# A change to a kernel

A Trainium2 kernel in raw Bass. Each change is traced through the code before it is run; then its result is given, and at the end why.

## The inputs

From the reference program:

~~~python
D_MODEL = 1024
BATCH = 1
SEQ = 256
DEPTH = 1
GRID_W = 64
CTX_LEN = 256
MLA_HEADS = 8
MLA_Q_RANK = 256
MLA_KV_RANK = 256
MLA_NOPE = 64
MLA_ROPE = 32
MLA_V = 64
MLA_SCALE = (MLA_NOPE + MLA_ROPE) ** -0.5
Q_BLOCK = 128
RET_HEADS = 4
RET_DK = 128
RET_DV = 128
RET_CHUNK = 128
D_FF = 2816
CONV_WIDTH = 3
ROPE_BASE = 10000.0
EPS = 1e-6
MLA_WIDTH = MLA_HEADS * MLA_V
RET_WIDTH = RET_HEADS * RET_DV
MIX_WIDTH = MLA_WIDTH + RET_WIDTH
IN_SIZES = (MLA_Q_RANK, MLA_KV_RANK, MLA_ROPE, RET_HEADS * RET_DK, RET_HEADS * RET_DK, RET_WIDTH, RET_WIDTH)
IN_SPLITS = tuple(int(v) for v in np.cumsum(IN_SIZES)[:-1])
IN_COLS = int(sum(IN_SIZES))
DEPTH_2 = 2
N_A_LAYERS = DEPTH_2 // 2
N_B_LAYERS = DEPTH_2 - N_A_LAYERS
CHUNK = 128
GMLP_WIDTH = 2 * D_MODEL
GMLP_GROUPS = 16
GMLP_GROUP_DIM = GMLP_WIDTH // GMLP_GROUPS
N_HEADS = 16
HEAD_DIM = D_MODEL // N_HEADS
FFN_HIDDEN = -(-8 * D_MODEL // (3 * 256)) * 256
_drawn_inputs = setup_inputs
def setup_inputs(seed=0):
    out = dict(first_inputs(seed))
    for name, value in second_inputs(seed + 1).items():
        if name != "x":
            out[name + "_2"] = value
    return out
def setup_inputs(seed=0):
    import zlib
    import numpy as np
    out = dict(_drawn_inputs(seed))
    spreads = {}
    factors = {'g_norm1': 8.0,
     'g_q': 8.0,
     'w_uq': 2.672,
     'g_kv': 8.0,
     'g_ret': 8.0,
     'g_norm2': 8.0,
     'conv_b': 8.0,
     'g_final': 2.728,
     'ada_b_2': 2.688,
     'pre_mix_g_2': 3.007,
     'post_ffn_g_2': 2.966,
     'a_b_in_2': 64.0,
     'a_ln_g_2': 56.347,
     'a_ln_b_2': 64.0,
     'kv_ada_b_2': 8.0,
     'kv_norm_g_2': 4.241,
     'k_norm_g_2': 8.0,
     'b_q_norm_g_2': 7.738,
     'post_mix_g_2': 5.688,
     'a_b_s_2': 7.993}
    for name, (base, spread) in spreads.items():
        noise = np.random.default_rng([zlib.crc32(name.encode()), seed]).standard_normal(out[name].shape)
        drawn = base * np.exp(spread * noise) if base else spread * noise
        out[name] = __import__('jax').numpy.asarray(drawn.astype(out[name].dtype))
    for name, factor in factors.items():
        out[name] = (out[name] * factor).astype(out[name].dtype)
    return out
~~~

## The kernel

This version passes the check below. Parts that the changes do not touch are left out, as marked.

~~~python
from contextlib import ExitStack
import numpy as np
import concourse.bass as bass
from concourse import mybir
ALU = mybir.AluOpType
ACT = mybir.ActivationFunctionType
AX = mybir.AxisListType
F32 = mybir.dt.float32
F32R = mybir.dt.float32r
P = 128
TOK = 256
NT = TOK // P
# ... lines 13 to 16 left out
MLA_H, NOPE, ROPE, MLA_V = 8, 64, 32, 64
QK = NOPE + ROPE
# ... lines 19 to 21 left out
NFF = FF // P
# ... lines 23 to 25 left out
FH, FD = 16, 64
FA = FD + 2
NEG = -1.0e30
# ... lines 29 to 35 stand in the diff
for _name, _w in CONST_PARTS:
    CONST_AT[_name] = CONST_W
    CONST_W += _w
def shape_constants():
    p = np.arange(P)
    tok = np.arange(TOK)
    c = np.zeros((P, CONST_W), np.float32)
    def put(name, value):
        c[:, CONST_AT[name]:CONST_AT[name] + value.shape[1]] = value
    put("ident", np.eye(P, dtype=np.float32))
# ... lines 46 to 52 stand in the diff
        put(name, f(ang).astype(np.float32).reshape(NT, P, RDK // 2).transpose(1, 0, 2).reshape(P, -1))
    half = ROPE // 2
    inv = (np.float32(10000.0) ** (-np.arange(0, half, 2, dtype=np.float32) / np.float32(half))).astype(np.float32)
    pos = np.stack([tok // GRID_W, tok % GRID_W], 1).astype(np.float32)
    ang = (pos[:, :, None] * inv[None, None, :]).astype(np.float32)
    for name, f in (("cos_m", np.cos), ("sin_m", np.sin)):
        put(name, f(ang).astype(np.float32).reshape(NT, P, half).transpose(1, 0, 2).reshape(P, -1))
    key = (np.arange(NT)[:, None] * P + p[None, :])
    put("diff", (tok[None, None, :] - key[:, :, None]).astype(np.float32).transpose(1, 0, 2).reshape(P, -1))
# ... lines 62 to 77 left out
EVACS = 22
# ... lines 79 to 134 left out
def build(nc, a, out):
    ctx = ExitStack()
    with ctx:
        def sb(name, shape, dt=F32):
            return ctx.enter_context(nc.sbuf_tensor(name, shape, dt))
        def sem(name):
            return ctx.enter_context(nc.semaphore(name))
        con = sb("con", [P, CONST_AT["diff"]])
        col = sb("col", [P, 3 * P])
        raw = sb("raw", [P, RAW, UNIT])
        wh = sb("wh", [P, 2, UNIT], F32R)
        wl = sb("wl", [P, 2, UNIT], F32R)
        au = sb("au", [P, 2, UNIT])
        acc = sb("acc", [P, UNIT])
        x = sb("x", [P, NT, D])
        gate = sb("gate", [P, 2, D])
        postg = sb("postg", [P, D])
        hraw = sb("hraw", [P, 2, HALF])
        eps = sb("eps", [P, 1])
        junk = hraw[:, :, :].rearrange("p a c -> p (a c)")
        cs = sb("cs", [P, 24])
        cs4 = sb("cs4", [P, KD, 4], F32R)
        cs0 = sb("cs0", [P, 4])
        modf = sb("modf", [P, 2, 16, 2])
        mod = sb("mod", [P, 10, 2, KD])
        ss = sb("ss", [P, 128])
        ms = sb("ms", [P, 128])
        rt = sb("rt", [P, 128])
        rs = sb("rs", [P, 128])
        lg = sb("lg", [P, 4, 8])
        bns = sb("bns", [P, 8, 6])
        bna = sb("bna", [P, 8, 2])
        nmax = sb("nmax", [P, 32])
        psumr = sb("psumr", [P, 32])
        prec = sb("prec", [P, 32])
        credit = sb("credit", [P, 16])
        f_rows = sb("f_rows", [FH, TOK])
        bf = sb("bf", [P, FH])
        gq = sb("gq", [P, 2, FD])
# ... lines 174 to 179 stand in the diff
        h_area = sb("h_area", [P, 16 * KB // 4])
        r_at = nc.sbuf_base + (-nc.sbuf_base) % 32
        r_area = sb("r_area", [P, 64 * KB // 4])
# ... lines 183 to 205 left out
        kt_m = in_r("kt_m", 0, [QK, MLA_H, 2 * TOK])
        qt_m = in_r("qt_m", 16, [QK, MLA_H, TOK])
        v_m = in_r("v_m", 24, [P, 4, MLA_H, MLA_V])
# ... lines 209 to 211 left out
        qk_st = in_h("qk_st", 0, [P, 2, MLA_H, QK])
        prob = in_h("prob", 8, [P, 2, HALF])
        prob_t = in_h("prob_t", 12, [P, 2, HALF])
# ... lines 215 to 233 left out
        kt_f = in_r("kt_f", 0, [FA, FH, TOK])
        qt_f = in_r("qt_f", 16, [FA, FH, TOK])
# ... lines 236 to 239 left out
        ka = in_h("ka", 0, [P, NT, FH, FA])
        ksq = in_r("ksq", 0, [P, NT, D])
        q_st = in_r("q_st", 48, [P, NT, D])
        qa = in_h("qa", 0, [P, NT, FH, FA])
        qsq = in_r("qsq", 40, [P, NT, D])
        prob_f = in_h("prob_f", 0, [P, 2, 384])
        prob_ft = in_h("prob_ft", 3, [P, 2, 384])
        sg = in_r("sg", 56, [P, NT, D])
        o_f = in_r("o_f", 40, [P, NT, D])
        ps = ctx.enter_context(nc.psum_tensor("ps", [P, 8, HALF], F32))
        def const(name):
            at = CONST_AT[name]
# ... lines 252 to 258 stand in the diff
        sin_m = const("sin_m").rearrange("p (t a c) -> p t a c", t=NT, a=2)
        def column(name, first=0, k=0):
            at = COL[(name, first)] + k
            return col[:, at:at + 1]
# ... lines 263 to 268 stand in the diff
            shape[at] = n
            return ap.broadcast_to(tuple(shape))
        in_c = sem("in_c")
# ... lines 272 to 320 left out
        evac = sem("evac")
# ... lines 322 to 339 left out
        kt_ready = sem("kt_ready")
        score = sem("score")
        max_ready = sem("max_ready")
# ... lines 343 to 348 stand in the diff
        rt_evac = sem("rt_evac")
        arg_ready = sem("arg_ready")
        mask_exp = sem("mask_exp")
# ... lines 352 to 384 left out
        ft_evac = sem("ft_evac")
        fs_done = sem("fs_done")
        fm_ready = sem("fm_ready")
# ... lines 388 to 393 stand in the diff
        def k_major(w, k0, k1, c0, c1):
            return w[k0 * P:k1 * P, c0:c1].rearrange("(k p) n -> p k n", p=P)
# ... lines 396 to 403 left out
        units.append(k_major(a["w_uq"][0], 0, 2, 0, MLA_H * QK))
# ... lines 405 to 423 left out
        units.append(k_major(a["kv_w_2"], 0, KD, 2048, 2048 + FH))
# ... lines 425 to 434 left out
        for g in range(10):
            if g < 3:
                w, bias, c0 = a["w_ada"][0], a["b_ada"][0], g * 2048
            elif g < 6:
                w, bias, c0 = a["ada_w_2"][0], a["ada_b_2"][0], (g - 3) * 2048
            elif g == 6:
                w, bias, c0 = a["kv_ada_w_2"], a["kv_ada_b_2"], 0
            else:
                w, bias, c0 = a["ada_w_2"][1], a["ada_b_2"][1], (g - 7) * 2048
# ... lines 444 to 447 left out
        def _(dve):
            steps = [0]
            def link(ins):
                steps[0] += 1
                ins.then_inc(dve_step, 1)
                dve.wait_ge(dve_step, steps[0])
# ... lines 454 to 459 left out
            def ada_part(v):
                g, k = v // 8, v % 8
                dve.wait_ge(au_loaded[v % 2], 16 * (v // 2 - 2))
                at = (16 if g > 2 else 0) + k
                if k == 0:
                    dve.wait_ge(acc_biased, 16 * g)
                else:
                    dve.wait_ge(acc_step, v - 8)
                nc.vector.scalar_tensor_tensor(acc[:, :], au[:, v % 2, :], cs[:, at:at + 1], acc[:, :],
                                               ALU.mult, ALU.add).then_inc(acc_step, 1)
                taken.append(("a", v))
# ... lines 471 to 578 left out
            nc.vector.memset(nmax[:, :], 0.0).then_inc(hid_dve, CREDIT)
# ... lines 580 to 633 left out
            def rope_m(xv, t, h, first, buf):
                c, s = cos_m[:, t], sin_m[:, t]
                if h > 1:
                    c, s = bcast(c, 1, h), bcast(s, 1, h)
# ... lines 638 to 642 left out
                link(nc.vector.tensor_tensor(w[3], x2, c, ALU.mult))
                nc.vector.tensor_tensor(x1, w[0], w[1], ALU.subtract)
                return nc.vector.tensor_tensor(x2, w[2], w[3], ALU.add)
            rope_buf = rtmp.rearrange("p (j h a c) -> p j h a c", j=4, h=MLA_H, a=2)
            dve.wait_ge(in_const, 16)
            for t in range(NT):
                xv = kpe[:, t, :].rearrange("p (a c) -> p a c", a=2)
                ins = rope_m(xv, t, 1, False, rope_buf[:, :, 0])
                if t == 0:
                    link(ins)
# ... lines 653 to 657 left out
            for t in range(NT):
                dve.wait_ge(q_evac, 2 * t + 2)
                xv = qk_st[:, t, :, NOPE:QK].rearrange("p h (a c) -> p h a c", a=2)
                ins = rope_m(xv, t, MLA_H, False, rope_buf)
# ... lines 662 to 664 left out
            for t in range(4):
                for half in range(2):
                    dve.wait_ge(kv_proj, 2 * t + half + 1)
                    src = ps[:, 4 + 2 * (t % 2) + half, :].rearrange("p (h c) -> p h c", h=4)
                    dve.wait_ge(k_evac, 2 * t + half + 1)
                    nc.vector.tensor_copy(v_m[:, t, 4 * half:4 * half + 4, :], src[:, :, NOPE:]).then_inc(v_evac, 1)
# ... lines 671 to 686 stand in the diff
            link(nc.vector.reciprocal(prec[:, 0:16], psumr[:, 0:16]))
            dve.wait_ge(pv_done, 2 * MLA_H)
            for t in range(NT):
                nc.vector.tensor_tensor(o[:, t, 0:HALF].rearrange("p (h c) -> p h c", h=MLA_H),
                                        ps[:, t, :].rearrange("p (h c) -> p h c", h=MLA_H),
                                        bcast(prec[:, t:16:2], 2, MLA_V), ALU.mult)
# ... lines 693 to 695 left out
            link(nc.vector.tensor_scalar(lg[:, 2, :], lg[:, 1, :], -float(TOK), None, ALU.mult))
            dve.wait_ge(diff_loaded, 16)
            for h in range(RH):
                link(nc.vector.tensor_scalar(mask[:, h, 0:2, :], d2, lg[:, 1, 4 + h:5 + h], None, ALU.mult))
                nc.vector.scalar_tensor_tensor(mask[:, h, 0:2, :], d2, lg[:, 0, h:h + 1], mask[:, h, 0:2, :],
                                               ALU.mult, ALU.min).then_inc(arg_ready, 1)
            for h in range(RH):
                dve.wait_ge(mask_ready, h + 1)
                for half in range(2):
# ... lines 705 to 707 left out
                    bank = 4 + 2 * (h % 2) + half
                    nc.vector.tensor_tensor(pr[:, h % 2, 2 * half:2 * half + 2, :],
                                            ps[:, bank, :].rearrange("p (k t) -> p k t", k=2),
# ... lines 711 to 715 left out
            link(ins)
            for j in range(NT * RH):
                ins = nc.vector.bn_aggr(bna[:, j, :], bns[:, j, :])
            link(ins)
            rstd(R_RET, 1.0, bna[:, :, 1])
            for t in range(NT):
# ... lines 722 to 726 left out
                link(ins)
# ... lines 728 to 745 left out
            def conv(pp, c, i=None):
                more = 0 if i is None else 4 * i
                dve.wait_ge(conv_base, 2 * (pp + 1) + 2 * more)
                bank = 4 + pp % 4
# ... lines 750 to 820 left out
            for b in range(4):
                part = vg[:, :, b * HALF:(b + 1) * HALF]
                for j, op in ((4 + 2 * b, ALU.mult), (5 + 2 * b, ALU.add)):
                    dve.wait_ge(bc_loaded[j % 4], 16 * (j // 4 + 1))
                    nc.vector.tensor_tensor(part, part, bcast(bc[:, j % 4, :], 1, NT), op).then_inc(affine, 1)
# ... lines 826 to 828 left out
            for q in range(4):
                dve.wait_ge(ws_turned, q + 1)
                nc.vector.tensor_tensor(wst[:, 4 * q:4 * q + 4, :], ps[:, q, :].rearrange("p (g t) -> p g t", g=4),
                                        bcast(tri, 1, 4), ALU.mult).then_inc(wst_ready, 1)
            for b, (before, after) in enumerate((((62, 63), ()), ((64, 65), (66, 67)), ((68, 69), (70, 71)),
# ... lines 834 to 841 left out
                for q in range(2):
                    bias = bcast(bc[:, nb % 4, :].rearrange("p (g t) -> p g t", g=4)[:, 2 * q:2 * q + 2, :], 2, NT)
# ... lines 844 to 879 left out
            for t in range(NT):
                c = R_AT[R_KH] + t * FH
                nc.vector.tensor_tensor(ka[:, t, :, 0:FD], k_st[:, t, :].rearrange("p (h c) -> p h c", h=FH),
                                        bcast(rs[:, c:c + FH], 2, FD), ALU.mult).then_inc(k_scaled, 1)
# ... lines 884 to 889 left out
            link(nc.vector.tensor_tensor(z, ps[:, 4, TOK:TOK + 32].rearrange("p (t h) -> p t h", t=NT),
                                         bcast(bf[:, :], 1, NT), ALU.add))
# ... lines 892 to 895 left out
            link(nc.vector.tensor_tensor(gq[:, 0, :], gq[:, 0, :], gq[:, 1, :], ALU.mult))
            link(nc.vector.tensor_scalar(gq[:, 0, :], gq[:, 0, :], FD ** -0.5, None, ALU.mult))
# ... lines 898 to 902 left out
            link(nc.vector.tensor_copy(dcum[:, :, :], ps[:, 5, 0:32].rearrange("p (t h) -> p t h", t=NT)))
# ... lines 904 to 916 left out
            for t in range(NT):
                c = R_AT[R_QH] + t * FH
                to = qa[:, t, :, 0:FD]
                link(nc.vector.tensor_tensor(to, q_st[:, t, :].rearrange("p (h c) -> p h c", h=FH),
                                             bcast(rs[:, c:c + FH], 2, FD), ALU.mult))
                nc.vector.tensor_tensor(to, to, bcast(gq[:, 0, :], 1, FH), ALU.mult)
            nc.vector.memset(qa[:, :, :, FD + 1:FD + 2], 1.0)
            nc.vector.tensor_copy(qa[:, :, :, FD], dcum[:, :, :]).then_inc(qa_ready, 1)
            take(WO)
            turned_heads(qt_f, 8)
# ... lines 927 to 957 stand in the diff
            evac_low(N_FOX, hl, hh, (2, 3))
            take(WO + 3)
# ... lines 960 to 965 left out
        def _(act):
            def hi_part(u, i=None):
# ... lines 968 to 974 left out
                nc.scalar.activation(wh[:, s % 2, 0:n], raw[:, u % RAW, 0:n], ACT.Copy).then_inc(hi_done, 1)
            def front_high(u):
# ... lines 977 to 981 left out
                nc.scalar.activation(wh[:, s % 2, 0:D], raw[:, u % RAW, 0:D], ACT.Copy).then_inc(hi_first, 1)
                nc.scalar.activation(wh[:, s % 2, D:], raw[:, u % RAW, D:], ACT.Copy).then_inc(hi_done, 1)
            def squares(r, pieces, sqj=junk, first=0):
                for j, src in enumerate(pieces, first):
# ... lines 986 to 989 left out
                    nc.scalar.activation(sqj[:, 0:n], src, ACT.Square, accum_out=ss[:, c:c + 1]).then_inc(sq_done, 1)
# ... lines 991 to 994 left out
            def row_root(r, t, split=False):
                c = R_AT[r]
                if not split:
                    act.wait_ge(sq_done, SQ_BASE[r] + t + 1)
                    nc.scalar.activation(rt[:, c + t:c + t + 1], ss[:, c + t:c + t + 1], ACT.Sqrt, scale=1.0 / D,
                                         bias=eps[:, :]).then_inc(rt_ready, 1)
                else:
                    act.wait_ge(sq_done, SQ_BASE[r] + 3)
                    nc.scalar.activation(rt[:, c + 2:c + 3], ss[:, c + 1:c + 2], ACT.Identity, scale=1.0 / D,
                                         bias=eps[:, :]).then_inc(beta_ready, 1)
                    links[0] += 1
                    act.wait_ge(beta_ready, links[0])
                    nc.scalar.activation(rt[:, c + 1:c + 2], ss[:, c + 2:c + 3], ACT.Sqrt, scale=1.0 / D,
                                         bias=rt[:, c + 2:c + 3]).then_inc(rt_ready, 1)
# ... lines 1009 to 1030 left out
            def evac_high(n, hi, pairs):
                for j in pairs:
# ... lines 1033 to 1040 left out
                    nc.scalar.activation(hi[:, k, :], hraw[:, 0, at:at + TOK], ACT.Copy).then_inc(t_hi, 1)
                    act.wait_ge(d_raw, 4 * n + j + 1)
                    nc.scalar.activation(hi[:, k + 1, :], hraw[:, 1, at:at + TOK], ACT.Copy).then_inc(t_hi, 1)
            def mod1_high(i):
# ... lines 1045 to 1048 left out
                nc.scalar.activation(wh[:, i % 2, :], mod1_w[k], ACT.Copy).then_inc(m_hi, 1)
# ... lines 1050 to 1059 left out
            nc.scalar.activation(cs0[:, 0:2], cs[:, 0:16:8], ACT.Copy).then_inc(cs_ready, 1)
# ... lines 1061 to 1076 left out
            for q in range(2, 4):
                nc.scalar.activation(m1[0:4, q * HALF:(q + 1) * HALF], ps[0:4, q, :], ACT.Copy).then_inc(m1_act, 1)
# ... lines 1079 to 1082 left out
            def take_evac(out_, src, fn=ACT.Copy):
                nc.scalar.activation(out_, src, fn).then_inc(evac, 1)
# ... lines 1085 to 1087 left out
            for t in range(4):
                if t < NT:
                    take_evac(cqkv[:, t, :], ps[:, (6, 1)[t], 0:256])
                bank = (7, 2, 4, 5)[t]
# ... lines 1092 to 1094 left out
            act.wait_ge(evac, 10)
# ... lines 1096 to 1116 left out
            for kc in range(2):
                act.wait_ge(c_turned, 1)
                nc.scalar.activation(cqt[:, kc, :], ps[:, 2, kc * TOK:(kc + 1) * TOK], ACT.Copy,
                                     scale=column("g_q", 0, kc)).then_inc(ct_ready, 1)
            for kc in range(2):
                act.wait_ge(c_turned, 2 + kc)
                nc.scalar.activation(ckt[:, kc, :], ps[:, (1, 3)[kc], :], ACT.Copy,
                                     scale=column("g_kv", 0, kc)).then_inc(ct_ready, 1)
            for t in range(NT):
                for part, (h0, h1) in enumerate(((0, 5), (5, 8))):
                    act.wait_ge(q_proj, 2 * t + part + 1)
                    nc.scalar.activation(qk_st[:, t, h0:h1, :],
                                         ps[:, 4 + 2 * t + part, 0:(h1 - h0) * QK].rearrange("p (h c) -> p h c",
                                                                                              h=h1 - h0),
                                         ACT.Copy).then_inc(q_evac, 1)
            for q in range(4):
                act.wait_ge(q_turned, 2)
                nc.scalar.activation(qt_m[:, 2 * q:2 * q + 2, :],
                                     ps[0:QK, q, :].rearrange("p (h t) -> p h t", h=2), ACT.Copy,
                                     scale=MLA_SCALE).then_inc(qt_ready, 1)
            def turn_keys(t):
                for half in range(2):
                    act.wait_ge(k_turned, 2 * t + half + 1)
                    nc.scalar.activation(kt_m[:, 4 * half:4 * half + 4, t * P:(t + 1) * P],
                                         ps[0:QK, 2 * (t % 2) + half, :].rearrange("p (h c) -> p h c", h=4),
                                         ACT.Copy).then_inc(kt_ready, 1)
            hi_part(14)
            for t in range(4):
                for half in range(2):
# ... lines 1146 to 1151 left out
                    nc.scalar.activation(qk_st[:, t % 2, 4 * half:4 * half + 4, 0:NOPE], src[:, :, 0:NOPE],
                                         ACT.Copy).then_inc(k_evac, 1)
                if t >= 1:
                    turn_keys(t - 1)
# ... lines 1156 to 1167 stand in the diff
                    dst = rqt[:, 2 * q:2 * q + 2, :]
                    src = ps[:, 4 + q, :].rearrange("p (h t) -> p h t", h=2)
                    nc.scalar.activation(dst, src, ACT.Copy).then_inc(rt_evac, 1)
                else:
                    bank = (6, 7, 2, 3)[q - 2]
                    nc.scalar.activation(rkt[:, q - 2, :], ps[:, bank, :], ACT.Copy, scale=RDK ** -0.5)\
                        .then_inc(rt_evac, 1)
            for h in range(RH):
# ... lines 1176 to 1178 left out
                nc.scalar.activation(mask[:, h, 0:2, :], mask[:, h, 0:2, :], ACT.Exp)
                nc.scalar.activation(mask[:, h, 2:4, :], diff[:, :, :], ACT.Exp, scale=lg[:, 0, h:h + 1],
                                     bias=lg[:, 2, h:h + 1])
                nc.scalar.activation(mt[:, :, :], diff[:, :, :], ACT.Exp, scale=lg[:, 1, 4 + h:5 + h],
                                     bias=lg[:, 2, 4 + h:5 + h]).then_inc(mask_exp, 1)
# ... lines 1184 to 1196 left out
            def ffn(f):
# ... lines 1198 to 1206 left out
                def first_step(pp, i=None):
                    more = 0 if i is None else 4 * i
                    c, bank = pp % 2, 4 + pp % 4
                    if f == 0:
                        up_wait(pp, i)
                        act.wait_ge(hid_pool, pp - 1 + CREDIT + more)
                        for half in range(2):
                            nc.scalar.activation(hu[:, c, half, :], ps[:, bank, half * TOK:(half + 1) * TOK],
                                                 ACT.Identity, scale=at_("conv_w", 0, 44 + half * NFF + pp, i),
                                                 bias=at_("conv_b", 0, half * NFF + pp, i)).then_inc(conv_base, 1)
                    else:
                        up_wait(pp, i)
                        act.wait_ge(hid_dve, NFF * (f - 1) + pp - 1 + CREDIT + more)
                        nc.scalar.activation(sl[:, c, :], ps[:, bank, 0:TOK], ACT.Silu).then_inc(silu_done, 1)
# ... lines 1221 to 1225 left out
                def high_step(pp, i=None):
# ... lines 1227 to 1232 left out
                    nc.scalar.activation(dst, hid[:, pp % 2:pp % 2 + 1, :], ACT.Copy).then_inc(gh_done, 1)
# ... lines 1234 to 1275 left out
            for b, (before, after) in enumerate((((62, 63), ()), ((64, 65), (66, 67)), ((68, 69), (70, 71)),
# ... lines 1277 to 1284 left out
                nc.scalar.activation(yh[:, b % 2], yr[:, :, :], ACT.Copy).then_inc(yh_ready, 1)
# ... lines 1286 to 1310 left out
            nc.scalar.activation(f_rows[:, :], ps[0:FH, 4, 0:TOK], ACT.Copy).then_inc(f_copied, 1)
            def turned_heads(to, base):
                for q in range(0, 8, 2):
                    act.wait_ge(f_turned, base + q + 1)
                    nc.scalar.activation(to[:, 2 * q:2 * q + 2, :],
                                         ps[0:FA, 4 + q % 4, :].rearrange("p (h t) -> p h t", h=2), ACT.Copy)\
                        .then_inc(act_step, 1)
            z, az, e1, mn, ln, ls = (fz[:, j] for j in range(6))
            for b in range(4):
# ... lines 1320 to 1325 left out
                for t in range(NT):
                    dst = q_st if b < 2 else sg
                    take_evac(dst[:, t, (b % 2) * HALF:(b % 2 + 1) * HALF], ps[:, 2 * (b % 2) + t, :],
                              ACT.Copy if b < 2 else ACT.Sigmoid)
                if b == 0:
                    act.wait_ge(f_pre, 1)
                    nc.scalar.activation(e1, az, ACT.Exp, scale=-1.0).then_inc(f_act, 1)
                    act.wait_ge(f_pre, 2)
                    nc.scalar.activation(ln, e1, ACT.Ln).then_inc(f_act, 1)
                if b == 2:
                    root(R_QH)
# ... lines 1337 to 1351 stand in the diff
            hi_part(WO + 3)
            root_table()
            front_high(WO + 4)
# ... lines 1355 to 1359 left out
        def _(pe):
            def three(to, lh, ll, rh, rl, start, stop):
                nc.tensor.matmul(to, lh, rh, start=start, stop=False, skip_group_check=True)
                nc.tensor.matmul(to, lh, rl, start=False, stop=False, skip_group_check=True)
                return nc.tensor.matmul(to, ll, rh, start=False, stop=stop, skip_group_check=True)
# ... lines 1365 to 1370 left out
            def turn(n, src):
                for t in range(NT):
                    for b in range(4):
# ... lines 1374 to 1379 left out
                        for q in range(2):
                            k = 4 * (b // 2) + b % 2 + 2 * q
                            at = q * TOK + t * P
                            ins = nc.tensor.transpose(ps[:, TURN_BANKS[n][b], at:at + P], src[:, t, k * P:(k + 1) * P],
                                                      ident)
# ... lines 1385 to 1441 left out
            nc.tensor.transpose(ps[:, 6, 0:24], vrow[0:24, 0, :], ident[0:24, 0:24]).then_inc(c_cols, 1)
            pe.wait_ge(cs_ready, 3)
            for k in range(KD):
                if k in SPLIT:
# ... lines 1446 to 1448 left out
                    for q in range(4):
                        qc = slice(q * HALF, (q + 1) * HALF)
                        nc.tensor.matmul(ps[0:4, q, :], cs4[:, k, :], wh[:, i % 2, qc], start=False, stop=False,
                                         skip_group_check=True)
                        ins = nc.tensor.matmul(ps[0:2, q, :], cs4[:, k, 0:2], wl[:, i % 2, qc], start=False,
                                               stop=False, skip_group_check=True)
                else:
                    pe.wait_ge(au_loaded[k] if k < 2 else mod1_loaded[k - 2], 16)
                    for q in range(4):
                        qc = slice(q * HALF, (q + 1) * HALF)
                        if k == 0:
                            ins = nc.tensor.matmul(ps[0:4, q, :], cs0[:, :], mod1_w[k][:, qc], start=True, stop=False,
                                                   skip_group_check=True)
# ... lines 1462 to 1481 left out
            def latent_part(u, tiles):
                w_hi, w_lo = unit(u, CKV)
                k0 = 3 * u
                for kk in range(min(3, KD - k0)):
# ... lines 1486 to 1488 left out
                    for hi, lo, t in tiles:
# ... lines 1490 to 1493 left out
                        bank = (7, 2)[t] if tiles is lat else 4 + t
# ... lines 1495 to 1508 left out
            for u, tiles, banks, freed in ((3, lat + con_, (0, 3, 6, 7), 3), (5, lat + con_, (1, 2, 4, 5), 10),
                                           (7, lat, (0, 3), 12), (9, lat, (6, 7), 14)):
                pe.wait_ge(evac, freed)
# ... lines 1512 to 1514 left out
            pe.wait_ge(evac, 18)
            for n, (bank, tiles) in enumerate(((2, (0, 1)), (1, (2, 3, 4, 5)), (3, (2, 3, 4, 5)))):
                if n == 2:
                    pe.wait_ge(evac, EVACS)
# ... lines 1519 to 1538 left out
            for t in range(NT):
# ... lines 1540 to 1542 left out
                for h in range(MLA_H):
                    at = (h % 2) * TOK + t * P
                    ins = nc.tensor.transpose(ps[0:QK, h // 2, at:at + P], qk_st[:, t, h, :], ident)
# ... lines 1546 to 1548 left out
            def turn_keys(t):
# ... lines 1550 to 1555 left out
                for h in range(MLA_H):
                    ins = nc.tensor.transpose(ps[0:QK, 2 * (t % 2) + h // 4, (h % 4) * P:(h % 4 + 1) * P],
                                              qk_st[:, t % 2, h, :], ident)
# ... lines 1559 to 1572 left out
                    turn_keys(t - 1)
            turn_keys(3)
            pe.wait_ge(v_evac, 8)
# ... lines 1576 to 1604 stand in the diff
            values(2 * MLA_H - 1)
            pe.wait_ge(ret_roped, 4)
            pe.wait_ge(p_ready, 2 * MLA_H)
            for q in range(2):
                for j in range(4):
# ... lines 1610 to 1616 stand in the diff
                ins.then_inc(r_turned, 1)
            pe.wait_ge(rt_evac, 6)
            def decayed(h):
# ... lines 1620 to 1771 left out
            for b in range(4):
                if b == 2:
                    pe.wait_ge(evac, EVACS + 2)
                    extract(7)
                    pe.wait_ge(ex_taken, EX_BASE[8])
                elif b == 3:
                    pe.wait_ge(evac, EVACS + 4)
# ... lines 1779 to 1783 left out
            for k in range(KD):
                ins = three(ps[0:FH, 4, 0:TOK], w_hi[:, k, :], w_lo[:, k, :], hh[:, k, :], hl[:, k, :], k == 0,
                            k == KD - 1)
            ins.then_inc(w_used, 1)
            def queries_gates(b):
                pe.wait_ge(evac, EVACS + 6 + 2 * b)
# ... lines 1790 to 1793 left out
            def turn_heads(src, base):
                for q in range(8):
# ... lines 1796 to 1798 left out
                    for j in range(4):
                        h, t = 2 * q + j // 2, j % 2
                        ins = nc.tensor.transpose(ps[0:FA, 4 + q % 4, j * P:(j + 1) * P], src[:, t, h, :], ident)
# ... lines 1802 to 1804 left out
            for t in range(NT):
                ins = nc.tensor.transpose(ps[:, 4, TOK + t * FH:TOK + (t + 1) * FH], f_rows[:, t * P:(t + 1) * P],
                                          ident[0:FH, 0:FH])
# ... lines 1808 to 1811 left out
            nc.tensor.matmul(ps[:, 5, 0:FH], tri, ls[:, 0, :], start=True, stop=True)
            nc.tensor.matmul(ps[:, 5, FH:2 * FH], tri, ls[:, 1, :], start=True, stop=False)
            nc.tensor.matmul(ps[:, 5, FH:2 * FH], ones, ls[:, 0, :], start=False, stop=True).then_inc(cum_done, 1)
# ... lines 1815 to 1820 left out
            pe.wait_ge(qa_ready, 1)
            turn_heads(qa, 8)
            pe.wait_ge(ft_evac, 8)
# ... lines 1824 to 1849 stand in the diff
                nc.tensor.matmul(ps[:, 2 + h // 8, cc], prob_ft[:, h % 2, P:2 * P], v_f[:, 0, vv], start=True,
# ... lines 1851 to 1860 stand in the diff
            fox_values(FH - 1)
            turn(N_FOX, o_f)
            for j in range(3):
# ... lines 1864 to 1869 left out
        def _(pool):
            steps = [0]
            def link(ins):
                steps[0] += 1
                ins.then_inc(pool_step, 1)
                pool.wait_ge(pool_step, steps[0])
# ... lines 1876 to 1905 left out
            pool.dma_start(gq[:, 1, :], a["k_norm_g_2"].partition_broadcast(P)).then_inc(in_small, 16)
            load_postg(0)
            start_acc(1)
# ... lines 1909 to 1914 stand in the diff
                    xv = src[:, t, :].rearrange("p (h a c) -> p h a c", h=RH, a=2)
                    s_ = bcast(sin_r[:, t, :], 1, RH)
                    c_ = bcast(bcast(cos_r[:, t, :], 1, 2), 1, RH)
                    nc.gpsimd.tensor_tensor(rb[:, :, 0, :], xv[:, :, 1, :], s_, ALU.mult)
                    link(nc.gpsimd.tensor_tensor(rb[:, :, 1, :], xv[:, :, 0, :], s_, ALU.mult))
                    link(nc.gpsimd.tensor_tensor(xv, xv, c_, ALU.mult))
# ... lines 1921 to 1925 left out
            pool.wait_ge(pv_done, 2 * MLA_H)
# ... lines 1927 to 1972 left out
            for src, sq, base in ((k_st, ksq, EVACS + 3), (q_st, qsq, EVACS + 11)):
                if src is q_st:
                    pool.wait_ge(k_scaled, NT)
                for t in range(NT):
                    pool.wait_ge(evac, base + t)
# ... lines 1978 to 2107 left out
~~~

## The check

Each version is built for the chip and then run in the instruction-level simulator with its race detector on. The run must end, and the outputs must be finite and agree with the reference within bounds. A version can fail by a data race, a semaphore race, a deadlock, NaN or inf, wrong values, a read of memory that it has not written, or a refusal by the build. The simulator fills memory that was never written with NaN and refuses most reads of bytes that still belong to an earlier tile.

## Change 1, to the kernel above

~~~diff
--- before.py
+++ after.py
@@ -29,7 +29,7 @@
 UNIT = 2048
 RAW = 4
 HALF = 512
-CONST_PARTS = [("ident", 128), ("ones", 128), ("tri", 128), ("neg", 128), ("pick", 512), ("cos_r", 128),
+CONST_PARTS = [("ident", 128), ("ones", 128), ("tri", 128), ("neg", 128), ("cos_r", 128),
                ("sin_r", 128), ("cos_m", 32), ("sin_m", 32), ("diff", 512)]
 CONST_AT = {}
 CONST_W = 0
@@ -46,7 +46,6 @@
     put("ones", np.ones((P, P), np.float32))
     put("tri", (p[:, None] <= p[None, :]).astype(np.float32))
     put("neg", np.where(p[None, :] <= p[:, None], 0.0, NEG).astype(np.float32))
-    put("pick", np.repeat((p[:, None] == np.arange(4)[None, :]).astype(np.float32), P, axis=1))
     inv = (np.float32(10000.0) ** (-np.arange(0, RDK, 2, dtype=np.float32) / np.float32(RDK))).astype(np.float32)
     ang = (tok.astype(np.float32)[:, None] * inv[None, :]).astype(np.float32)
     for name, f in (("cos_r", np.cos), ("sin_r", np.sin)):
@@ -174,6 +173,8 @@
         fz = sb("fz", [P, 6, NT, FH])
         dcum = sb("dcum", [P, NT, FH])
         vrow = junk[:, 0:3 * P].rearrange("p (t c) -> p t c", t=3)
+        ident_r = sb("ident_r", [P, P], F32R)
+        neg_r = sb("neg_r", [P, P], F32R)
         KB = 1024
         sb("gap", [P, (864 - nc.sbuf_base) % KB // 4])
         h_at = nc.sbuf_base + (-nc.sbuf_base) % 32
@@ -252,7 +253,6 @@
             return con[:, at:at + dict(CONST_PARTS)[name]]
         ident, ones = const("ident"), const("ones")
         tri, neg = const("tri"), const("neg")
-        pick = const("pick").rearrange("p (r c) -> p r c", r=4)
         cos_r = const("cos_r").rearrange("p (t c) -> p t c", t=NT)
         sin_r = const("sin_r").rearrange("p (t c) -> p t c", t=NT)
         cos_m = const("cos_m").rearrange("p (t a c) -> p t a c", t=NT, a=2)
@@ -263,6 +263,10 @@
         def columns(name, k, n, first=0):
             at = COL[(name, first)] + k
             return col[:, at:at + n]
+        SCORE_BANKS = (4, 5, 2, 3)
+        FOX_BANKS = (4, 5, 1, 3, 4, 5, 1, 3, 4, 5, 4, 5, 0, 2, 4, 5)
+        def fox_bank(h):
+            return FOX_BANKS[h]
         def bcast(ap, at, n):
             ap = ap.unsqueeze(at)
             shape = list(ap.shape)
@@ -343,6 +347,7 @@
         p_ready = sem("p_ready")
         p_turned = sem("p_turned")
         pt_ready = sem("pt_ready")
+        pt_act = sem("pt_act")
         pv_done = sem("pv_done")
         ret_roped = sem("ret_roped")
         r_turned = sem("r_turned")
@@ -388,6 +393,9 @@
         fp_ready = sem("fp_ready")
         fp_turned = sem("fp_turned")
         fpt_ready = sem("fpt_ready")
+        fpt_act = sem("fpt_act")
+        neg_ready = sem("neg_ready")
+        fo_first = sem("fo_first")
         fpv_done = sem("fpv_done")
         fo_ready = sem("fo_ready")
         out_sent = sem("out_sent")
@@ -671,16 +679,18 @@
                 nc.vector.tensor_copy(qk_st[:, t % 2, :, NOPE:QK], bcast(kpe[:, t, :], 1, MLA_H)).then_inc(k_full, 1)
             def head_max(it):
                 dve.wait_ge(score, it + 1)
-                nc.vector.tensor_reduce(nmax[:, it:it + 1], ps[:, 4 + it % 2, :], AX.X, ALU.max,
+                nc.vector.tensor_reduce(nmax[:, it:it + 1], ps[:, SCORE_BANKS[it % 4], :], AX.X, ALU.max,
                                         negate=True).then_inc(max_ready, 1)
             head_max(0)
+            head_max(1)
             for it in range(2 * MLA_H):
-                if it + 1 < 2 * MLA_H:
-                    head_max(it + 1)
-                dve.wait_ge(p_turned, it + 1)
-                if it >= 2:
-                    dve.wait_ge(pv_done, it - 1)
-                nc.vector.tensor_copy(prob_t[:, it % 2, :], ps[:, 6 + it % 2, :]).then_inc(pt_ready, 1)
+                if it + 2 < 2 * MLA_H:
+                    head_max(it + 2)
+                if it % 2 == 0:
+                    dve.wait_ge(p_turned, it + 1)
+                    if it >= 2:
+                        dve.wait_ge(pv_done, it - 1)
+                    nc.vector.tensor_copy(prob_t[:, 0, :], ps[:, 6, :]).then_inc(pt_ready, 1)
                 if it % 4 == 3:
                     ada_part(17 + it // 4)
             dve.wait_ge(p_ready, 2 * MLA_H)
@@ -927,31 +937,42 @@
             take(WO + 1)
             def fox_max(h):
                 dve.wait_ge(fs_done, h + 1)
-                nc.vector.tensor_reduce(nmax[:, 2 * h:2 * h + 1], ps[:, 4 + h % 2, 0:P], AX.X, ALU.max, negate=True)
-                nc.vector.tensor_reduce(nmax[:, 2 * h + 1:2 * h + 2], ps[:, 4 + h % 2, P:3 * P], AX.X, ALU.max,
+                bank = fox_bank(h)
+                nc.vector.tensor_reduce(nmax[:, 2 * h:2 * h + 1], ps[:, bank, 0:P], AX.X, ALU.max, negate=True)
+                nc.vector.tensor_reduce(nmax[:, 2 * h + 1:2 * h + 2], ps[:, bank, P:3 * P], AX.X, ALU.max,
                                         negate=True).then_inc(fm_ready, 1)
-            fox_max(0)
-            for h in range(FH):
-                if h + 1 < FH:
-                    fox_max(h + 1)
-                dve.wait_ge(fp_turned, h + 1)
-                if h >= 2:
-                    dve.wait_ge(fpv_done, h - 1)
-                nc.vector.tensor_copy(prob_ft[:, h % 2, :], ps[:, 6 + h % 2, 0:384]).then_inc(fpt_ready, 1)
-                if h % 3 == 1 and h < 15:
-                    ada_part(72 + h // 3)
-            dve.wait_ge(fp_ready, 2 * FH)
-            link(nc.vector.reciprocal(prec[:, :], psumr[:, :]))
-            dve.wait_ge(fpv_done, FH)
-            dve.wait_ge(evac, EVACS + 16)
-            for t in range(NT):
-                for half in range(2):
+            def fox_half(half):
+                dve.wait_ge(fp_ready, 16 * (half + 1))
+                link(nc.vector.reciprocal(prec[:, 16 * half:16 * half + 16], psumr[:, 16 * half:16 * half + 16]))
+                dve.wait_ge(fpv_done, 8 * (half + 1))
+                for t in range(NT):
                     sums = prec[:, 16 * half + t:16 * half + 16:2]
                     to = o_f[:, t, half * HALF:(half + 1) * HALF]
                     ins = nc.vector.tensor_tensor(to.rearrange("p (h c) -> p h c", h=8),
                                                   ps[:, 2 * t + half, :].rearrange("p (h c) -> p h c", h=8),
                                                   bcast(sums, 2, FD), ALU.mult)
-                link(ins)
+                if half == 0:
+                    ins.then_inc(fo_first, 1)
+                else:
+                    link(ins)
+            fox_max(0)
+            fox_max(1)
+            for h in range(FH):
+                if h + 2 < FH:
+                    fox_max(h + 2)
+                if h % 2 == 0:
+                    dve.wait_ge(fp_turned, h + 1)
+                    if h >= 2:
+                        dve.wait_ge(fpv_done, h - 1)
+                    nc.vector.tensor_copy(prob_ft[:, 0, :], ps[:, 6, 0:384]).then_inc(fpt_ready, 1)
+                if h == 8:
+                    fox_half(0)
+                if h % 3 == 1 and h < 15:
+                    ada_part(72 + h // 3)
+            fox_half(1)
+            dve.wait_ge(evac, EVACS + 16)
+            dve.wait_ge(fo_first, 1)
+            for t in range(NT):
                 nc.vector.tensor_tensor(o_f[:, t, :], o_f[:, t, :], sg[:, t, :], ALU.mult).then_inc(xn_ready, 1)
             evac_low(N_FOX, hl, hh, (0, 1))
             take(WO + 2)
@@ -1156,12 +1177,20 @@
             turn_keys(3)
             act.wait_ge(in_small, 16 * 4)
             nc.scalar.activation(lg[:, 1, :], lg[:, 3, :], ACT.Exp).then_inc(lg_exp, 1)
+            def copy_probs(it):
+                act.wait_ge(p_turned, it + 1)
+                if it >= 2:
+                    act.wait_ge(pv_done, it - 1)
+                nc.scalar.activation(prob_t[:, 1, :], ps[:, 7, :], ACT.Copy).then_inc(pt_act, 1)
             for it in range(2 * MLA_H):
                 act.wait_ge(max_ready, it + 1)
                 if it >= 2:
                     act.wait_ge(p_turned, it - 1)
-                nc.scalar.activation(prob[:, it % 2, :], ps[:, 4 + it % 2, :], ACT.Exp, bias=nmax[:, it:it + 1],
-                                     accum_out=psumr[:, it:it + 1]).then_inc(p_ready, 1)
+                nc.scalar.activation(prob[:, it % 2, :], ps[:, SCORE_BANKS[it % 4], :], ACT.Exp,
+                                     bias=nmax[:, it:it + 1], accum_out=psumr[:, it:it + 1]).then_inc(p_ready, 1)
+                if it % 2 == 0 and it >= 2:
+                    copy_probs(it - 1)
+            copy_probs(2 * MLA_H - 1)
             for q in range(6):
                 act.wait_ge(r_turned, q + 1)
                 if q < 2:
@@ -1337,15 +1366,23 @@
                     turned_heads(kt_f, 0)
             hi_part(WO + 1)
             turned_heads(qt_f, 8)
+            def fox_copy(h):
+                act.wait_ge(fp_turned, h + 1)
+                if h >= 2:
+                    act.wait_ge(fpv_done, h - 1)
+                nc.scalar.activation(prob_ft[:, 1, :], ps[:, 7, 0:384], ACT.Copy).then_inc(fpt_act, 1)
             for h in range(FH):
                 act.wait_ge(fm_ready, h + 1)
                 if h >= 2:
                     act.wait_ge(fp_turned, h - 1)
                 for t in range(NT):
                     lo_, hi_ = (0, P) if t == 0 else (P, 3 * P)
-                    nc.scalar.activation(prob_f[:, h % 2, lo_:hi_], ps[:, 4 + h % 2, lo_:hi_], ACT.Exp,
+                    nc.scalar.activation(prob_f[:, h % 2, lo_:hi_], ps[:, fox_bank(h), lo_:hi_], ACT.Exp,
                                          bias=nmax[:, 2 * h + t:2 * h + t + 1],
                                          accum_out=psumr[:, 2 * h + t:2 * h + t + 1]).then_inc(fp_ready, 1)
+                if h % 2 == 0 and h >= 2:
+                    fox_copy(h - 1)
+            fox_copy(FH - 1)
             evac_high(N_FOX, hh, (0, 1))
             hi_part(WO + 2)
             evac_high(N_FOX, hh, (2, 3))
@@ -1576,29 +1613,30 @@
             pe.wait_ge(kt_ready, 8)
             def scores(it):
                 h, t = it // 2, it % 2
-                if it >= 2:
-                    pe.wait_ge(p_ready, it - 1)
-                nc.tensor.matmul(ps[:, 4 + it % 2, :], qt_m[:, h, t * P:(t + 1) * P], kt_m[:, h, :], start=True,
+                if it >= 4:
+                    pe.wait_ge(p_ready, it - 3)
+                nc.tensor.matmul(ps[:, SCORE_BANKS[it % 4], :], qt_m[:, h, t * P:(t + 1) * P], kt_m[:, h, :], start=True,
                                  stop=True).then_inc(score, 1)
             def turn_probs(it):
                 pe.wait_ge(p_ready, it + 1)
                 if it >= 2:
-                    pe.wait_ge(pt_ready, it - 1)
+                    pe.wait_ge(pt_act if it % 2 else pt_ready, it // 2)
                 for q in range(4):
                     ins = nc.tensor.transpose(ps[:, 6 + it % 2, q * P:(q + 1) * P],
                                               prob[:, it % 2, q * P:(q + 1) * P], ident)
                 ins.then_inc(p_turned, 1)
             def values(it):
                 h, t = it // 2, it % 2
-                pe.wait_ge(pt_ready, it + 1)
+                pe.wait_ge(pt_act if it % 2 else pt_ready, it // 2 + 1)
                 for q in range(4):
                     ins = nc.tensor.matmul(ps[:, t, h * MLA_V:(h + 1) * MLA_V], prob_t[:, it % 2, q * P:(q + 1) * P],
                                            v_m[:, q, h, :], start=(q == 0), stop=(q == 3))
                 ins.then_inc(pv_done, 1)
             scores(0)
+            scores(1)
             for it in range(2 * MLA_H):
-                if it + 1 < 2 * MLA_H:
-                    scores(it + 1)
+                if it + 2 < 2 * MLA_H:
+                    scores(it + 2)
                 turn_probs(it)
                 if it >= 1:
                     values(it - 1)
@@ -1610,7 +1648,6 @@
                     h, t = 2 * q + j // 2, j % 2
                     ins = nc.tensor.transpose(ps[:, 4 + q, j * P:(j + 1) * P], rq[:, t, h * RDK:(h + 1) * RDK], ident)
                 ins.then_inc(r_turned, 1)
-            pe.wait_ge(pt_ready, 2 * MLA_H)
             for h, bank in enumerate((6, 7, 2, 3)):
                 for t in range(4):
                     ins = nc.tensor.transpose(ps[:, bank, t * P:(t + 1) * P], rk[:, t, h * RDK:(h + 1) * RDK], ident)
@@ -1824,26 +1861,29 @@
             pe.wait_ge(act_step, 8)
             pe.wait_ge(evac, EVACS + 16)
             def fox_scores(h):
-                if h >= 2:
-                    pe.wait_ge(fp_ready, 2 * (h - 1))
-                bank = 4 + h % 2
+                bank = fox_bank(h)
+                held = [j for j in range(h) if fox_bank(j) == bank]
+                if held:
+                    pe.wait_ge(fp_ready, 2 * held[-1] + 2)
+                if bank in (0, 2):
+                    pe.wait_ge(fo_first, 1)
                 nc.tensor.matmul(ps[:, bank, 0:P], qt_f[:, h, 0:P], kt_f[:, h, 0:P], start=True, stop=False,
                                  skip_group_check=True)
-                nc.tensor.matmul(ps[:, bank, 0:P], ident, neg, start=False, stop=True, skip_group_check=True)
                 nc.tensor.matmul(ps[:, bank, P:3 * P], qt_f[:, h, P:2 * P], kt_f[:, h, :], start=False, stop=False,
                                  skip_group_check=True)
-                nc.tensor.matmul(ps[:, bank, 2 * P:3 * P], ident, neg, start=False, stop=True,
+                own = ps[:, bank, :].rearrange("p (a c) -> p a c", a=2)[:, :, 0:P]
+                nc.tensor.matmul(own, ident_r[:, :], bcast(neg_r[:, :], 1, 2), start=False, stop=True,
                                  skip_group_check=True).then_inc(fs_done, 1)
             def fox_turn(h):
                 pe.wait_ge(fp_ready, 2 * h + 2)
                 if h >= 2:
-                    pe.wait_ge(fpt_ready, h - 1)
+                    pe.wait_ge(fpt_act if h % 2 else fpt_ready, h // 2)
                 for q in range(3):
                     ins = nc.tensor.transpose(ps[:, 6 + h % 2, q * P:(q + 1) * P],
                                               prob_f[:, h % 2, q * P:(q + 1) * P], ident)
                 ins.then_inc(fp_turned, 1)
             def fox_values(h):
-                pe.wait_ge(fpt_ready, h + 1)
+                pe.wait_ge(fpt_act if h % 2 else fpt_ready, h // 2 + 1)
                 cc = slice((h % 8) * FD, (h % 8 + 1) * FD)
                 vv = slice(h * FD, (h + 1) * FD)
                 nc.tensor.matmul(ps[:, h // 8, cc], prob_ft[:, h % 2, 0:P], v_f[:, 0, vv], start=True, stop=True)
@@ -1851,10 +1891,12 @@
                                  stop=False)
                 nc.tensor.matmul(ps[:, 2 + h // 8, cc], prob_ft[:, h % 2, 2 * P:3 * P], v_f[:, 1, vv], start=False,
                                  stop=True).then_inc(fpv_done, 1)
+            pe.wait_ge(neg_ready, 2)
             fox_scores(0)
+            fox_scores(1)
             for h in range(FH):
-                if h + 1 < FH:
-                    fox_scores(h + 1)
+                if h + 2 < FH:
+                    fox_scores(h + 2)
                 fox_turn(h)
                 if h >= 1:
                     fox_values(h - 1)
@@ -1909,6 +1951,8 @@
             pool.wait_ge(evac, 20)
             pool.wait_ge(sq_done, SQ_BASE[R_C + 1])
             pool.wait_ge(in_const, 16)
+            nc.gpsimd.tensor_copy(ident_r[:, :], ident).then_inc(neg_ready, 1)
+            nc.gpsimd.tensor_copy(neg_r[:, :], neg).then_inc(neg_ready, 1)
             rb = rtmp_pool.rearrange("p (h a c) -> p h a c", h=RH, a=2)
             for src in (rq, rk):
                 for t in range(NT):
~~~

### Trace

1. Hunks in order.
 - `CONST_PARTS`, `put`, `const("pick")`: the 512-column constant goes.
 - New `ident_r`, `neg_r`, [128,128] F32R each, before the gap.
 - `SCORE_BANKS` (4,5,2,3), a 16-entry `FOX_BANKS`, and `fox_bank`.
 - New semaphores `pt_act`, `fpt_act`, `neg_ready`, `fo_first`.
 - Vector MLA: maxima run two ahead; only even turns copy `ps[:,6]` to `prob_t[:,0]`.
 - Vector Fox: the same scheme with `fox_half`; normalisation is split.
 - Scalar: `copy_probs` and `fox_copy` take odd turns from bank 7.
 - Tensor: scores two ahead, waits renumbered, one `pt_ready` wait removed, one masked matmul over two blocks.
 - Pool: two copies fill `ident_r` and `neg_r`.

2. Layout. `con` shrinks by 512*4 = 2048 bytes per partition, and the new tiles add 2*128*4 = 1024. The net is minus 1024, so `(864 - nc.sbuf_base) % KB` gives the same gap. The h and r areas move down by exactly 1 KiB and alignment is kept. Offsets in `con` are found by name. Whether an omitted line uses `pick` cannot be seen; every printed use is removed.

3. New operands. Does anything read `ident_r` before it is written? Pool waits `in_const` 16, then each copy does `.then_inc(neg_ready, 1)`; Tensor has `pe.wait_ge(neg_ready, 2)` before `fox_scores(0)`. Both copies are SBUF to SBUF, which Pool may do. The load lines of `con` are omitted; Pool reads `cos_r` and `sin_r`, on either side of these columns' old neighbour, under that same wait.

4. MLA score banks at the start. Scores 0..3 use 4, 5, 2, 3. Banks 4..7 held the key/value projections, and `pe.wait_ge(v_evac, 8)` precedes. Banks 2 and 3 held the turned keys, and `pe.wait_ge(kt_ready, 8)` precedes. Values write banks 0 and 1, so there is no overlap.

5. MLA reuse. `scores(4)` rewrites bank 4 after `p_ready` 1, meaning exp 0 is complete; exp 0 itself waited for `max_ready` 1, so both readers are done. `scores(9)` uses bank 5 after `p_ready` 6, exp 5. `scores(15)` uses bank 3 after `p_ready` 12, exp 11. These agree with `it - 3`.

6. MLA probability counts. Vector copies even turns: copy 0 makes `pt_ready` 1, copy 14 makes 8. Scalar copy 1 makes `pt_act` 1, copy 15 makes 8. `turn_probs(2)` waits `pt_ready` 1, `turn_probs(3)` waits `pt_act` 1, `turn_probs(15)` waits `pt_act` 7, which is copy 13. `values(1)` waits `pt_act` 1, `values(14)` waits `pt_ready` 8. Overwriting `prob_t[:,1]` by copy 3 waits `pv_done` 2, so values 1 has read it. All match.

7. Can MLA lock up? Scalar order is exp 0, 1, 2, copy 1, exp 3, 4, copy 3. Tensor order is scores 0, 1, 2, turn 0, scores 3, turn 1, values 0, scores 4, turn 2, values 1, scores 5, turn 3. Values 1 needs copy 1, which needs turn 1 and exp 2; exp 2 needs turn 0 and maximum 2, which Vector takes before copy 0. Exp 4 needs turn 2 and maximum 4, taken before copy 2. Copy 3 needs turn 3 and values 1, both issued ahead. At the end exp 15 needs turn 13, turn 15 follows, then copy 15 and values 15. The chain advances.

8. Removed `pe.wait_ge(pt_ready, 2 * MLA_H)` guarded banks 6 and 7 before the `rk` transposes. Tensor has by then waited `pt_ready` 8 in values 14 and `pt_act` 8 in values 15. Banks 2 and 3, new score banks, are covered by `pe.wait_ge(p_ready, 2 * MLA_H)`. Omitted lines that might still count `pt_ready` to 16 are not visible.

9. Fox banks. Values of heads 0..7 write banks 0 and 2; heads 8..15 write 1 and 3. Scores 2, 3, 6, 7 use 1 and 3. Does `values(8)` overwrite unread scores? It follows turn 8, which waited `fp_ready` 18, so exps 6 and 7 are complete. Scores 12 and 13 use banks 0 and 2 after `fo_first` 1, which comes after `fox_half(0)` read `2 * t + half`, that is 0 and 2. Before the phase, `pe.wait_ge(evac, EVACS + 16)` stands ahead of `fox_scores`, and the gate evacuations of banks 0..3 are the last of that count.

10. `held[-1]`: score 4 waits `fp_ready` 2, score 8 waits 10, score 10 waits 18, score 11 waits 20, score 14 waits 22. Two `fp_ready` increments per head make 2j+2 correct for each.

11. Fox lock-up around head 8. Score 10 needs exp 8, which needs maximum 8 (Vector at h=6) and turn 6. Score 11 needs exp 9, behind Scalar's copy 7, which needs turn 7 and values 5. Vector at h=8 takes maximum 10, copy 8 after turn 8, then waits `fpv_done` 8, values 7; Tensor issues that in trip 8 once copy 7 is done. Score 12 in trip 10 then meets `fo_first`. Nothing before it depends on score 12, and copy 8, which values 8 needs, precedes `fox_half(0)`. No cycle.

12. Masked scores. The first matmul with `start=True` clears the bank's bits and writes columns 0:128. The second finds bits clear at 128:384 and overwrites. `own` is [128,2,256] cut to 0:128, so columns 0:128 and 256:384; both have bits set, so the mask adds. The Trainium skill's PSUM page states exactly this overwrite or accumulate rule. Columns 256:384 are the own block of t=1, as in the removed lines. The output is 256 columns in one bank, both operands are F32R, and a plain and an F32R matmul already share a bank in the `cs0`/`cs4` code. Does -1e30 lose precision in F32R? Rounding leaves it hugely negative, and identity weights are exact.

13. `fox_half`. For half 0, `fp_ready` 16 covers psumr 0..15, and the reciprocal is linked. `o_f` occupies r-area 40..48 KiB; its earlier holder `qsq` served the norms behind `qa`, and Tensor's scores follow `qa_ready`. Writing at h=8 therefore does not meet it. `kt_f` and `qt_f` end at 32 KiB, `q_st` starts at 48. The final gate multiply waits `fo_first` 1 for half 0, and `link(ins)` for half 1; Vector completes its strict FIFO in order. The moved `evac` wait still precedes reading `sg`.

14. Fox copies. Copy 3 on Scalar overwrites `prob_ft[:,1]` after `fpv_done` 2. `fox_turn(15)` waits `fpt_act` 7, `fox_values(15)` waits 8. The bytes under `prob_ft` were `qa`; the copy follows `fp_turned`, hence Tensor's reads of `qa`. Scalar and Vector read different banks: 7 and 6 for copies, while each score bank passes from maximum to exp by `fm_ready`.

15. Weighing. No fault follows from the printed lines. The riskiest new access is score 12 written into bank 0 while it holds finished values; `pe.wait_ge(fo_first, 1)` closes it. Remaining risk lies in omitted uses of `pick` or old counts, and in the builder's view of the broadcast F32R moving operand. The forecast is a pass.

Verdict before the run: it passes the check (chance of passing: 84 in 100).

### Result

The version passed the check. It also gave the right result on a Trainium2 chip.

## Why change 1 passed

A near version deadlocked:

~~~text
DeadlockException: Deadlock detected!
simulate(): machine quiescent with 17 timeline(s) still parked — deadlock:
  Core 0: PE waits for DVE, DVE waits for PE.
  The program has branches, so an instruction said to be still to come may never run.
  Core 0: PE is stuck at I-8232 (Matmult, kernel.py:1868): fo_first (Sem235) is 0 and must be >= 1. DVE I-1666 (TensorTensor, kernel.py:950) would add 1, but comes 7 instructions after I-1656, where DVE is stuck.
[cut]
~~~

From that version to this one:

~~~diff
--- before.py
+++ after.py
@@ -265,6 +265,7 @@
             return col[:, at:at + n]
         SCORE_BANKS = (4, 5, 2, 3)
+        FOX_BANKS = (4, 5, 1, 3, 4, 5, 1, 3, 4, 5, 4, 5, 0, 2, 4, 5)
         def fox_bank(h):
-            return (4, 5, 1, 3)[h % 4] if h < 8 else (4, 5, 0, 2)[h % 4]
+            return FOX_BANKS[h]
         def bcast(ap, at, n):
             ap = ap.unsqueeze(at)
@@ -1861,9 +1862,10 @@
             pe.wait_ge(evac, EVACS + 16)
             def fox_scores(h):
-                if h >= 4:
-                    pe.wait_ge(fp_ready, 2 * (h - 3))
-                if h == 10:
+                bank = fox_bank(h)
+                held = [j for j in range(h) if fox_bank(j) == bank]
+                if held:
+                    pe.wait_ge(fp_ready, 2 * held[-1] + 2)
+                if bank in (0, 2):
                     pe.wait_ge(fo_first, 1)
-                bank = fox_bank(h)
                 nc.tensor.matmul(ps[:, bank, 0:P], qt_f[:, h, 0:P], kt_f[:, h, 0:P], start=True, stop=False,
                                  skip_group_check=True)
~~~

Bank 0 is where this could most easily have locked up. Scores may enter it only after `fox_half(0)` has read the finished values. That half waits `fpv_done` 8, so it needs `fox_values(7)`, which Tensor issues in trip 8 after `fox_scores(10)` and `fox_turn(8)`.

In the near version `(4, 5, 0, 2)[h % 4]` gives head 10 bank 0, and `if h == 10:` makes Tensor wait for `fo_first` there. Values 7 then lie behind the wait that needs them. Vector also needs `fs_done` 11 for `fox_max(10)`, which comes before `fox_half(0)`. The message shows Tensor waiting on `fo_first` at 0, with Vector 7 instructions short of the increment; that Vector stop is likely `fox_max(10)`.

`FOX_BANKS` puts heads 10 and 11 in banks 4 and 5 and moves banks 0 and 2 to heads 12 and 13. Score 12 is issued in trip 10, after values 7 in trip 8. `fox_max(12)` follows `fox_half(0)`, so neither engine needs score 12 first. The early reuse of banks 4 and 5 is guarded by `2 * held[-1] + 2`: score 10 waits `fp_ready` 18, that is exp 8, which precedes copy 7 on Scalar.

The rule, that an in-order queue must not wait on work behind it, follows from the code and the message.

The trace in hindsight. The forecast was right. Step 11 decided it: values 7 are issued in trip 8, and score 12 meets `fo_first` in trip 10. Step 10's counts agree: 2, 10, 18, 20, 22. Step 15 names the `fo_first` wait as the closing line; that wait protects the data, while the near version had it too and deadlocked, so the bank table is what keeps the program live. One remark in step 3 is false but decides nothing: `cos_r` and `sin_r` do not stand on either side of the removed `pick`, since in `CONST_PARTS` both come after it and `neg` stands before it. Step 15's doubt about the broadcast F32R operand is settled by the simulator pass and the chip's right result, for this program. Steps 2, 3 and 8 leaned on left-out lines for other uses of `pick`, the load of `con` and further counts of `pt_ready`; the pass settles that none breaks the check.

To carry over. When scores are issued further ahead into banks freed by another engine, place the first score that waits for the release in Tensor's issue order, and check that every matmul the release needs is issued before it.
